# A change to a kernel

A Trainium2 kernel in raw Bass. Each change is traced through the code before it is run; then its result is given, and at the end why.

## The inputs

From the reference program:

~~~python
D_MODEL = 1024
BATCH = 1
SEQ = 256
DEPTH = 2
GRID_W = 64
CTX_LEN = 256
ATTN_HEADS = 4
ATTN_HEAD_DIM = 64
ATTN_V_DIM = 2 * ATTN_HEAD_DIM
ATTN_WIDTH = ATTN_HEADS * ATTN_V_DIM
CONV_WIDTH = D_MODEL // 4
CONV_K = 3
POOL_WIDTH = D_MODEL // 4
POOL_WINDOWS = (2, 4, 8, 16)
POOL_GROUPS = len(POOL_WINDOWS)
POOL_GROUP_DIM = POOL_WIDTH // POOL_GROUPS
MIX_WIDTH = ATTN_WIDTH + CONV_WIDTH + POOL_WIDTH
D_FF = 2816
ROPE_BASE = 10000.0
Q_BLOCK = 128
N_MOD = 9
EPS = 1e-6
COL_SIZES = (ATTN_WIDTH, ATTN_WIDTH, ATTN_WIDTH, CONV_WIDTH, CONV_WIDTH, CONV_WIDTH, POOL_WIDTH)
COL_SPLITS = tuple(int(v) for v in np.cumsum(COL_SIZES)[:-1])
IN_COLS = sum(COL_SIZES)
kernel_name = "hymba_diffattn_conv_pool_macaron_dit"
_drawn_inputs = setup_inputs
def setup_inputs(seed: int = 0) -> dict:
    key = jax.random.key(seed)
    ks = jax.random.split(key, 20)
    def n(k, shape, s):
        return jax.random.normal(k, shape, jnp.float32) * s
    return {
        "x": n(ks[0], (BATCH, SEQ, D_MODEL), 1.0),
        "c": n(ks[1], (BATCH, D_MODEL), 1.0),
        "ctx": n(ks[2], (BATCH, CTX_LEN, D_MODEL), 1.0),
        "c_ctx": n(ks[3], (D_MODEL,), 1.0),
        "norm_w": 1.0 + n(ks[4], (DEPTH, 3, D_MODEL), 0.1),
        "w_mod": n(ks[5], (DEPTH, D_MODEL, N_MOD * D_MODEL), 0.5 * D_MODEL ** -0.5),
        "b_mod": n(ks[6], (DEPTH, N_MOD * D_MODEL), 0.02),
        "ffn1_w_gu": n(ks[7], (DEPTH, D_MODEL, 2 * D_FF), D_MODEL ** -0.5),
        "ffn1_w_down": n(ks[8], (DEPTH, D_FF, D_MODEL), D_FF ** -0.5),
        "ffn2_w_gu": n(ks[9], (DEPTH, D_MODEL, 2 * D_FF), D_MODEL ** -0.5),
        "ffn2_w_down": n(ks[10], (DEPTH, D_FF, D_MODEL), D_FF ** -0.5),
        "w_in": n(ks[11], (DEPTH, D_MODEL, IN_COLS), D_MODEL ** -0.5),
        "w_out": n(ks[12], (DEPTH, MIX_WIDTH, D_MODEL), MIX_WIDTH ** -0.5),
        "q_norm_w": 1.0 + n(ks[13], (DEPTH, ATTN_HEAD_DIM), 0.1),
        "k_norm_w": 1.0 + n(ks[14], (DEPTH, ATTN_HEAD_DIM), 0.1),
        "lambda_qk": n(ks[15], (DEPTH, 4, ATTN_HEAD_DIM), 0.1),
        "subln_w": 1.0 + n(ks[16], (DEPTH, ATTN_V_DIM), 0.1),
        "conv_w": n(ks[17], (DEPTH, CONV_K, CONV_WIDTH), CONV_K ** -0.5),
        "pool_w": n(ks[18], (DEPTH, POOL_GROUPS, POOL_GROUP_DIM, POOL_GROUP_DIM), POOL_GROUP_DIM ** -0.5),
        "pool_scale": 1.0 + n(ks[19], (DEPTH, POOL_WIDTH), 0.1),
    }
def setup_inputs(seed=0):
    import zlib
    import numpy as np
    out = dict(_drawn_inputs(seed))
    spreads = {}
    factors = {'q_norm_w': 5.227, 'k_norm_w': 5.438, 'lambda_qk': 8.0, 'pool_scale': 3.214}
    for name, (base, spread) in spreads.items():
        noise = np.random.default_rng([zlib.crc32(name.encode()), seed]).standard_normal(out[name].shape)
        drawn = base * np.exp(spread * noise) if base else spread * noise
        out[name] = __import__('jax').numpy.asarray(drawn.astype(out[name].dtype))
    for name, factor in factors.items():
        out[name] = (out[name] * factor).astype(out[name].dtype)
    return out
~~~

## The kernel

This version passes the check below. Parts that the changes do not touch are left out, as marked.

~~~python
import math
from contextlib import ExitStack
import numpy as np
import concourse.bass as bass
from concourse import mybir
from concourse.alu_op_type import AluOpType as ALU
F32, F32R = mybir.dt.float32, mybir.dt.float32r
ACT = mybir.ActivationFunctionType
AX = mybir.AxisListType
P = 128
D = 1024
DC = D // P
S = 256
T = 2 * S
DEPTH = 2
F_FF = 2816
FC = F_FF // P
H = 4
DH = 64
N_MOD = 9
# ... lines 21 to 25 left out
TILES = 8
BLK = TILES * P
RING = 5
SPL = 4
GU = 2 * FC
DN = FC
HALF = DN // 2
QKB, CB, VB, OB = 8, 8, 4, 8
VQ = QKB
CQ = VQ + VB
OQ = CQ + CB
STEPS = 2 * CB
C_SLOTS = (6, 7, 0, 1, 2, 3, 4, 5)
TAIL_CHUNKS = (6, 7, 4, 5, 0, 1, 2, 3)
FFN = GU + DN
MIX = VB + QKB + CB + OB
PER_LAYER = 2 * FFN + MIX
NB = DEPTH * PER_LAYER
HN = D // 2
PAIRS = DC // 2
UNITS = DEPTH * N_MOD * 2
UC = HN // P * 2
START_UNITS = 4
# ... lines 49 to 54 left out
DN_BANKS = ((0, 1, 2, 3), (4, 6, 7, 5))
FIRST = 3
FIRST_BANKS = ((0, 1, 2), (0, 1, 2), (5, 6, 7), (0, 1, 2), (0, 1, 2), (0, 1, 2))
# ... lines 58 to 65 stand in the diff
                  ("eps", 1), ("sel", 8), ("ones", P),
                  ("qw", DEPTH), ("kw", DEPTH), ("subln", DEPTH), ("conv", DEPTH * 2 * 3),
                  ("pscale", DEPTH * 2),
                  ("cos", S), ("sin", S), ("rcnt", 2 * S), ("halves", P),
                  ("ident", P), ("poolw", DEPTH * 2 * P), ("pick", 64)):
    COLS[_name] = (_at, _n)
    _at += _n
NCOL = _at
EARLY = COLS["qw"][0]
NLAM = DEPTH * 4 * DH
def program(nc, wstream, wmod, cols, x_t, out):
    with ExitStack() as ctx:
        def sb(name, shape, dt=F32):
# ... lines 79 to 115 stand in the diff
        hidden.close()
        wm0_place = ExitStack()
        wm0 = wm0_place.enter_context(nc.sbuf_tensor("wm0", [P, PAIRS, START_UNITS, 2, HN], F32))
        wm0_rows = wm0_place.enter_context(nc.sbuf_tensor("wm0_rows", [P, HN], F32))
        lamk = wm0_place.enter_context(nc.sbuf_tensor("lamk", [P, NLAM], F32))
        lamt = wm0_place.enter_context(nc.sbuf_tensor("lamt", [P, 2, DH], F32))
        wm0_place.close()
        kq = sb("kq", [P, 8, T])
        vt = sb("vt", [P, 4, T])
        cx = sb("cx", [P, 8, T])
# ... lines 126 to 132 stand in the diff
        difT = sb("difT", [P, 2, 4, P])
        of = sb("of", [P, 4, H, P])
        pad0 = sb("pad0", [P, 2, PW])
# ... lines 136 to 145 stand in the diff
            assert i + n <= COLS[name][1]
            return K[:, a:a + n]
        cols_in = sem("cols_in")
        x_in = sem("x_in")
        raw_in = [sem(f"raw_in{i}") for i in range(RING)]
        hi_done = sem("hi_done")
        lo_done = sem("lo_done")
        block_done = sem("block_done")
# ... lines 154 to 165 left out
        mod_col = sem("mod_col")
        part_done = sem("part_done")
        h_done = sem("h_done")
        sq_done = sem("sq_done")
        ssq_done = sem("ssq_done")
        stat_done = sem("stat_done")
        ln_done = sem("ln_done")
        rstd_done = sem("rstd_done")
# ... lines 174 to 176 left out
        silu_done = sem("silu_done")
        mul_done = sem("mul_done")
        ah_done = sem("ah_done")
        al_done = sem("al_done")
# ... lines 181 to 208 left out
        pool_mm = sem("pool_mm")
        dve_step = sem("dve_step")
        lam_in = sem("lam_in")
# ... lines 212 to 223 stand in the diff
            return width(m) // S
        ADDED = DC - 1
        def staggered(m):
            return 0 < m < 5
        JOINT = DC // 2
# ... lines 229 to 232 left out
        PART0 = {0: 0, 1: 7, 2: 11, 3: 18, 5: 25}
        def h_count(m, d, s):
            late = (JOINT if m != 1 else 0) + JOINT * s
            return H0[m] + d + 1 + (late if m < 4 and d >= JOINT else 0)
# ... lines 237 to 240 left out
        def stat_count(m, s):
            return ST0[m] + 1 + (s if staggered(m) else 0)
# ... lines 243 to 270 left out
        def _(sp):
            sp.dma_start(K[:, 0:EARLY], cols[:, 0:EARLY]).then_inc(cols_in, 16)
# ... lines 273 to 280 left out
            for n in range(NB):
                if n >= RING:
                    sp.wait_ge(block_done, n - RING + 1)
                sp.dma_start(raw[:, n % RING, :], wstream[n]).then_inc(raw_in[n % RING], 16)
# ... lines 285 to 292 left out
        def _(pool):
            u0 = START_UNITS * PAIRS
            for c in range(2):
                pool.dma_start(wm[:, c, :, :].rearrange("p a n -> p (a n)"), wmod[u0 + c]).then_inc(wm_in[c], 16)
# ... lines 297 to 325 left out
        def _(act):
            def split(n):
                act.wait_ge(raw_in[n % RING], 16 * (n // RING + 1))
                if n >= SPL:
                    act.wait_ge(block_done, n - SPL + 1)
                act.activation(whi[:, n % SPL, :, :].rearrange("p a b -> p (a b)"), raw[:, n % RING, :], ACT.Copy)\
                    .then_inc(hi_done, 1)
            def split_next(n):
                if n + SPL < NB:
                    split(n + SPL)
            def silu(f, j, n0, w):
                act.wait_ge(block_done, n0 + 2 * j + 2)
                if FC * f + j >= 2:
                    act.wait_ge(mul_done, FC * f + j - 1)
                act.activation(sil[:, j % 2, 0:w], ps[:, gu_bank(f, 2 * j), 0:w], ACT.Silu).then_inc(silu_done, 1)
            def hidden_high(f, j, w):
                act.wait_ge(mul_done, FC * f + j + 1)
                act.activation(ah[:, j * T:j * T + w], af[:, j % 2, 0:w], ACT.Copy).then_inc(ah_done, 1)
            def ffn(l, st):
                f = 2 * l + (st == 2)
                n0 = PER_LAYER * l + (0 if st == 0 else FFN + MIX)
                m = 3 * l + st
                w = width(m)
                for j in range(FC):
                    split_next(n0 + 2 * j)
                    if j:
                        hidden_high(f, j - 1, w)
                    split_next(n0 + 2 * j + 1)
                    silu(f, j, n0, w)
# ... lines 355 to 392 stand in the diff
                a, b = (0, width(m)) if s is None else (s * S, s * S + S)
                q = s or 0
                if m > 0:
                    act.wait_ge(h_done, h_count(m - 1, d, q))
                elif d == 0:
                    act.wait_ge(x_in, 16)
                if d >= 2:
                    act.wait_ge(ssq_done, add_count(m, d - 2, q))
                elif m > 0:
                    act.wait_ge(stat_done, ST0[m])
                act.activation(sq[:, d % 2, a:b], h[:, d, a:b], ACT.Square).then_inc(sq_done, 1)
            def root(m, s):
                a, g = slice(s * S, (s + 1) * S), 2 * m + s + 1
                act.wait_ge(stat_done, stat_count(m, s))
                act.activation(lnv[:, a], ps[:, STAT_BANK[m], a], ACT.Ln, bias=col("eps"), scale=1.0 / D)\
                    .then_inc(ln_done, 1)
                act.wait_ge(ln_done, g)
                act.activation(rstd[:, a], lnv[:, a], ACT.Exp, scale=-0.5).then_inc(rstd_done, 1)
            def high(m, s, d):
                l, st = divmod(m, 3)
                g = xstep(m, d, s)
                act.wait_ge(xt_done, g)
                act.activation(xh[:, d, s * S:(s + 1) * S], xt[:, (g - 1) % 4, :], ACT.Identity,
                               bias=modc[:, N_MOD * l + 3 * st, d, s:s + 1]).then_inc(xh_done, 1)
            def boundary(m, n):
                for d in range(JOINT, DC):
                    square(m, d, 0)
                split(n)
                root(m, 0)
                for d in range(DC):
                    high(m, 0, d)
                    if d == 2:
                        split(n + 1)
                    if d == 5:
                        split(n + 2)
                for d in range(JOINT, DC):
                    square(m, d, 1)
                split(n + 3)
                root(m, 1)
                for d in range(DC):
                    high(m, 1, d)
            def mixer(l):
# ... lines 435 to 437 left out
                def lnexp(c):
# ... lines 439 to 442 left out
                    act.activation(lnk[:, 0:wid(c)], ps[:, stat_bank(c), 0:wid(c)], ACT.Ln, bias=col("eps"),
                                   scale=1.0 / DH).then_inc(lnk_done, 1)
# ... lines 445 to 449 left out
                for b in range(QKB):
                    split_next(n0 + b)
                    act.wait_ge(block_done, n0 + b + 1)
                    act.activation(kq[:, b, 0:wid(b)], ps[:, b % 4, 0:wid(b)], ACT.Copy).then_inc(evac, 1)
# ... lines 454 to 460 left out
                def unit_exp(k):
# ... lines 462 to 467 left out
                    for b in range(2):
                        for j in range(len(hds)):
                            keys = slice(j * wk, (j + 1) * wk)
                            ins = act.activation(prob[:, u % 2, b, keys], ps[:, 2 * (u % 2) + b, keys], ACT.Exp,
                                                 bias=nmax[:, u % 2, b, j:j + 1],
# ... lines 473 to 491 left out
                def tile_rstd(t, p):
# ... lines 493 to 505 left out
                    act.activation(rq[:, g % 2, :], lnk[:, :], ACT.Exp, scale=-0.5).then_inc(orstd, 1)
                def chunk_high(k):
                    c = TAIL_CHUNKS[k]
                    act.wait_ge(y_done, 4 * l + k + 1)
                    act.activation(xh[:, c, 0:w], cx[:, c, 0:w], ACT.Copy).then_inc(ch_done, 1)
                def tile_high(t):
                    act.wait_ge(os_done, TB[l] + t + 1)
                    act.activation(xh[:, 0:H, t * P:(t + 1) * P], of[:, t, :, :], ACT.Copy).then_inc(yh_done, 1)
# ... lines 514 to 519 left out
                act.wait_ge(block_done, n0 + CQ)
                for t in sorted(range(4), key=value_copied):
                    act.activation(vt[:, t, :], ps[:, 4 + t, :], ACT.Copy).then_inc(evac, 1)
# ... lines 523 to 543 left out
                split_next(n0 + OQ - 1)
                tile_high(0)
                tile_high(1)
                chunk_high(3)
# ... lines 548 to 570 stand in the diff
            for d in range(DC):
                square(0, d)
            split(0)
            split(1)
            root(0, 0)
            root(0, 1)
            for d in range(DC):
                high(0, 0, d)
                if d == 5:
                    split(2)
            for d in range(DC):
                high(0, 1, d)
            split(3)
            act.wait_ge(lam_red, 1)
            act.activation(lamc[:, :, 2:4], lamc[:, :, 0:2], ACT.Exp).then_inc(lam_exp, 1)
# ... lines 586 to 594 stand in the diff
            def own(ins):
                steps[0] += 1
                ins.then_inc(dve_step, 1)
                dve.wait_ge(dve_step, steps[0])
            def split(n):
                dve.wait_ge(hi_done, n + 1)
                dve.tensor_tensor(wlo[:, n % RING, :, :].rearrange("p a b -> p (a b)"), raw[:, n % RING, :],
                                  whi[:, n % SPL, :, :].rearrange("p a b -> p (a b)").bitcast(F32), ALU.subtract)\
                    .then_inc(lo_done, 1)
            def split_next(n):
                if n + SPL < NB:
                    split(n + SPL)
            def mod_pair(u, p):
# ... lines 608 to 611 left out
                for r in range(2):
                    c = 2 * p + r
                    for v in range(2):
                        sc = cs[:, 2 * c + v:2 * c + v + 1]
                        src, acc = wm[:, p % 2, r, :], macc[:, v, :]
# ... lines 617 to 624 left out
            def mod_rows_out(f):
                dve.wait_ge(mod_sum, SET_ENDS[f])
                dve.tensor_copy(mrows[:, :], ps[:, ROWS_BANK, 0:P]).then_inc(mod_rows, 1)
            def mod_columns(f):
# ... lines 629 to 631 left out
                bias = col("b_mod", u0 * UC, n * UC).rearrange("p (u j v) -> p u j v", u=n, v=2)
                flat = modc[:, :, :, :].rearrange("p a b c -> p (a b c)")[:, u0 * UC:(u0 + n) * UC]
                dve.tensor_tensor(flat.rearrange("p (u j v) -> p u j v", u=n, v=2), turned, bias, ALU.add)\
                    .then_inc(mod_col, n)
            def hidden(f, j, w):
                dve.wait_ge(silu_done, FC * f + j + 1)
                dve.tensor_tensor(af[:, j % 2, 0:w], sil[:, j % 2, 0:w], ps[:, gu_bank(f, 2 * j + 1), 0:w], ALU.mult)\
                    .then_inc(mul_done, 1)
            def hidden_low(f, j, w):
                dve.wait_ge(ah_done, FC * f + j + 1)
                dst = slice(j * T, j * T + w)
                dve.tensor_tensor(al[:, dst], af[:, j % 2, 0:w], ah[:, dst].bitcast(F32), ALU.subtract)\
                    .then_inc(al_done, 1)
            def gate_columns(m):
                l, st = divmod(m, 3)
                dve.wait_ge(mod_col, 2 * (N_MOD * l + 3 * st + 3))
                own(dve.tensor_scalar(gcol[:, m, :, :], modc[:, N_MOD * l + 3 * st + 2, :, :],
                                      1.0 if st == 1 else 0.5, None, ALU.mult))
            def update(m, d, bank, s=None):
                for v in range(streams(m + 1)) if s is None else (s,):
                    ins = dve.scalar_tensor_tensor(h[:, d, v * S:(v + 1) * S], ps[:, bank, v * S:(v + 1) * S],
                                                   gcol[:, m, d, v:v + 1], h[:, d, v * S:(v + 1) * S],
                                                   ALU.mult, ALU.add)
                ins.then_inc(h_done, 1)
            def add_square(m, d, s=None):
                a, b = (0, width(m)) if s is None else (s * S, s * S + S)
                q = s or 0
                dve.wait_ge(sq_done, sq_count(m, d, q))
                if d == 0:
                    if m > 0:
                        dve.wait_ge(stat_done, ST0[m])
                    dve.tensor_copy(ssq[:, a:b], sq[:, 0, a:b]).then_inc(ssq_done, 1)
                else:
                    dve.wait_ge(ssq_done, add_count(m, d, q) - 1)
                    dve.tensor_tensor(ssq[:, a:b], ssq[:, a:b], sq[:, d % 2, a:b], ALU.add).then_inc(ssq_done, 1)
            def scale_columns(m):
                l, st = divmod(m, 3)
                dve.wait_ge(mod_col, 2 * (N_MOD * l + 3 * st + 2))
                own(dve.scalar_tensor_tensor(
                    acol[:, m, :, :].rearrange("p a b -> p (a b)"),
                    modc[:, N_MOD * l + 3 * st + 1, :, :].rearrange("p a b -> p (a b)"), 1.0,
                    col("norm_w", m * DC * 2, DC * 2), ALU.add, ALU.mult))
# ... lines 674 to 690 left out
            def norm_stream(m, s):
                for d in range(DC):
                    scaled(m, s, d)
                    if d >= 2:
                        low(m, s, d - 2)
                low(m, s, DC - 2)
                low(m, s, DC - 1)
            def part(m, d, s, n):
                k = d - JOINT
                if m != 1:
                    dve.wait_ge(h_done, H0[m] + JOINT + k + 1)
                if s == 0 or (m != 1 and d < DC - 1):
                    dve.wait_ge(part_done, PART0[m] + JOINT * s + k + 1)
                elif m == 1:
                    dve.wait_ge(block_done, n - TAIL + k + 1)
                else:
                    dve.wait_ge(block_done, n)
            def boundary(m, n, banks):
                for d in range(JOINT, DC):
                    part(m - 1, d, 0, n)
                    update(m - 1, d, banks[0][d % 4], 0)
                    if d > JOINT:
                        add_square(m, d - 1, 0)
                split(n)
                for d in range(DC):
                    scaled(m, 0, d)
                    if d >= 2:
                        low(m, 0, d - 2)
                    if d == 3:
                        split(n + 1)
                    if d == 6:
                        split(n + 2)
                low(m, 0, DC - 2)
                low(m, 0, DC - 1)
                for d in range(JOINT, DC):
                    part(m - 1, d, 1, n)
                    update(m - 1, d, banks[1][d % 4], 1)
                    if d > JOINT:
                        add_square(m, d - 1, 1)
                split(n + 3)
                norm_stream(m, 1)
            def ffn(l, st):
# ... lines 733 to 751 left out
                hidden_low(f, FC - 1, w)
                nd = n0 + GU
                for b in range(HALF - 1):
                    split_next(nd + b)
                    mods(GU + b)
                    if nu and b == ROWS_AT[f]:
                        mod_rows_out(f)
# ... lines 759 to 819 stand in the diff
                cw = COLS["conv"][0] + (2 * l + c) * 3
                u, y = cu[:, c, 0:ns, :], sv(c)
                dve.wait_ge(evac, EV[l] + CQ + 5 + c)
                dve.wait_ge(pads_zero, 2 * l + 1)
                own(dve.tensor_tensor(u[:, :, 1:S + 1], sv(c), sv(2 + c), ALU.mult))
                own(dve.tensor_scalar(y, u[:, :, 1:S + 1], K[:, cw + 1:cw + 2], None, ALU.mult))
                own(dve.scalar_tensor_tensor(y, u[:, :, 0:S], K[:, cw:cw + 1], y, ALU.mult, ALU.add))
                own(dve.scalar_tensor_tensor(y, u[:, :, 2:S + 2], K[:, cw + 2:cw + 3], y, ALU.mult, ALU.add))
            def conv_gate(l, c):
                w = ntile(l)
                dve.wait_ge(evac, EV[l] + CQ + 7 + c)
                dve.tensor_tensor(cx[:, 4 + c, 0:w], cx[:, c, 0:w], cx[:, 4 + c, 0:w], ALU.mult).then_inc(y_done, 1)
# ... lines 832 to 837 left out
            def pool_window(l, c, k):
                ns = ntile(l) // S
                src, dst = (pad0, pad1) if k % 2 == 0 else (pad1, pad0)
# ... lines 841 to 849 left out
            def pool_end(l, c):
                ns = ntile(l) // S
                u = cx[:, 6 + c, 0:ns * S].rearrange("p (s t) -> p s t", t=S)
                dve.tensor_tensor(u, cy[:, 0:ns, :], u, ALU.subtract).then_inc(pooled_done, 1)
# ... lines 854 to 861 left out
            def rope(l, b):
# ... lines 863 to 865 left out
                dve.scalar_tensor_tensor(kq[:, b, 0:wb], kq[:, b, 0:wb], col("kw", l) if b < 4 else qws[:, l:l + 1],
                                         rq[:, b % 2, 0:wb], ALU.mult, ALU.mult).then_inc(qk_used, 1)
# ... lines 868 to 871 left out
                dve.tensor_tensor(kq[:, b, 0:S], kq[:, b, 0:S], rot[:, :], ALU.add).then_inc(qk_ready, 1)
# ... lines 873 to 886 left out
            def mixer(l):
# ... lines 888 to 930 left out
                def tile_scale(t):
# ... lines 932 to 934 left out
                    dve.scalar_tensor_tensor(flat(of[:, t, :, :]), flat(of[:, t, :, :]), lamc[:, l, 6:7],
                                             rq[:, g % 2, :], ALU.mult, ALU.mult).then_inc(os_done, 1)
# ... lines 937 to 983 left out
                split_next(n0 + OQ - 1)
                for t in range(NT[l]):
                    tile_low(t)
# ... lines 987 to 1015 stand in the diff
                add_square(0, d)
            split(0)
# ... lines 1018 to 1022 left out
            bias = col("b_mod", 0, START_UNITS * UC).rearrange("p (u j v) -> p u j v", u=START_UNITS, v=2)
            flat = modc[:, :, :, :].rearrange("p a b c -> p (a b c)")[:, 0:START_UNITS * UC]
            dve.tensor_tensor(flat.rearrange("p (u j v) -> p u j v", u=START_UNITS, v=2), turned, bias, ALU.add)\
                .then_inc(mod_col, START_UNITS)
            dve.wait_ge(mod_col, START_UNITS)
# ... lines 1028 to 1035 left out
            norm_stream(0, 1)
            split(3)
            dve.wait_ge(lam_in, 16)
            lambda_sums()
            dve.wait_ge(cols2_in, 16)
            lambda_ends()
# ... lines 1042 to 1050 stand in the diff
                pe.matmul(out_ap, hi_w, hi_x, start=start, stop=False)
                pe.matmul(out_ap, hi_w, lo_x, start=False, stop=False)
                return pe.matmul(out_ap, lo_w, hi_x, start=False, stop=stop)
            def column_block(n, bank, a, b, last=True, between=None):
                pe.wait_ge(lo_done, n + 1)
# ... lines 1056 to 1060 left out
                if last:
                    ins.then_inc(block_done, 1)
                return ins
            def first_blocks(m, n):
                for s in range(streams(m)):
                    a, b = s * S, (s + 1) * S
                    last = s == streams(m) - 1
                    for c in range(DC):
                        pe.wait_ge(xl_done, xstep(m, c, s))
                        for q in range(2):
                            if c == 0:
                                pe.wait_ge(lo_done, n + q + 1)
                            ins = three(ps[:, FIRST_BANKS[m][q], a:b], whi[:, (n + q) % SPL, c, :],
                                        wlo[:, (n + q) % RING, c, :], xh[:, c, a:b], xl[:, c, a:b],
                                        c == 0, c == DC - 1)
                            if last and c == DC - 1:
                                ins.then_inc(block_done, 1)
# ... lines 1078 to 1132 stand in the diff
                for c in range(DC):
                    if c % 2 == 0 or c == DC - 1:
                        pe.wait_ge(wm0_in[(c + 1) // 2], 16)
                    for u in range(START_UNITS):
                        ins = pe.matmul(ps[32 * u:32 * u + 2, 5, :], cs[:, 2 * c:2 * c + 2],
# ... lines 1138 to 1153 left out
            def mod_turn(f):
                pe.wait_ge(mod_rows, f + 1)
                pe.transpose(ps[:, TURN_BANK, 0:P], mrows[:, :], col("ident", 0, P)).then_inc(mod_turned, 1)
            def norm_stat(m, s=None):
                a, b = (0, width(m)) if s is None else (s * S, s * S + S)
                q = s or 0
                pe.wait_ge(ssq_done, add_count(m, ADDED - 1, q))
                pe.matmul(ps[:, STAT_BANK[m], a:b], col("ones", 0, P), ssq[:, a:b], start=True, stop=False)
                pe.wait_ge(sq_done, sq_count(m, DC - 1, q))
                pe.matmul(ps[:, STAT_BANK[m], a:b], col("ones", 0, P), sq[:, (DC - 1) % 2, a:b], start=False, stop=True)\
                    .then_inc(stat_done, 1)
            def ffn(l, st):
# ... lines 1166 to 1170 left out
                F0 = FC * f
                first_blocks(m, n0)
                for i in range(GU // 4):
                    for e in range(FIRST if i == 0 else 0, 4):
                        if e % 2 == 0 and i:
                            pe.wait_ge(mul_done, F0 + 2 * i + e // 2 - 1)
# ... lines 1177 to 1179 left out
                def down(hf, b, order, banks, a=0, z=w, first=0, final=HALF - 1, parts=0):
                    n = n0 + GU + HALF * hf + b
                    pe.wait_ge(lo_done, n + 1)
                    for r, d in order:
                        if hf == 0 and b == 0 and r == 0:
                            pe.wait_ge(mul_done, F0 + FC - (d < 2))
                        src = (2 * b + r) * T
                        ins = three(ps[:, banks[d], a:z], whi[:, n % SPL, 4 * r + d, :],
                                    wlo[:, n % RING, 4 * r + d, :], ah[:, src + a:src + z], al[:, src + a:src + z],
                                    b == first and r == 0, b == final and r == 1)
                        if r == 1 and d < parts:
                            ins.then_inc(part_done, 1)
                    return ins
                by_row = [(r, d) for r in range(2) for d in range(4)]
                by_bank = [(r, d) for d in range(4) for r in range(2)]
                pairs = [(r, d) for g in range(2) for r in range(2) for d in (2 * g, 2 * g + 1)]
                for b in range(HALF):
                    pe.wait_ge(al_done, F0 + 2 * b + 2)
                    down(0, b, pairs if b == 0 else by_row, DN_BANKS[0]).then_inc(block_done, 1)
                    if nu == GU // 4 and b in (1, 5):
                        mod_sums(f, u0 + nu - 2 + b // 4)
                    if f == 0 and b == 8:
                        mod_sums(f, LATE_UNIT)
                    if nu and b == ROWS_AT[f] + 1:
                        mod_turn(f)
# ... lines 1205 to 1210 stand in the diff
                pe.wait_ge(h_done, H0[m] + JOINT)
                for b in range(main, HALF - 1):
                    down(1, b, by_row, DN_BANKS[0], 0, S, first=main)
                down(1, HALF - 1, by_bank, DN_BANKS[0], 0, S, first=main, parts=4)
                pe.wait_ge(h_done, H0[m] + 2 * JOINT)
                for b in range(main, HALF - 1):
                    down(1, b, by_row, DN_BANKS[1], S, T, first=main).then_inc(block_done, 1)
                    if b == main:
                        norm_stat(m + 1, 0)
                down(1, HALF - 1, by_bank, DN_BANKS[1], S, T, first=main, parts=3).then_inc(block_done, 1)
            def mixer(l):
# ... lines 1222 to 1240 left out
                def value_block(b):
                    n = n0 + VQ + b
                    pe.wait_ge(lo_done, n + 1)
# ... lines 1244 to 1250 left out
                    ins.then_inc(block_done, 1)
                us = units(l)
                def scores(k):
# ... lines 1254 to 1259 left out
                    for j, hd in enumerate(hds):
                        for b in range(2):
                            rows = slice(DH * b, DH * b + DH)
# ... lines 1263 to 1303 left out
                def half_block(p):
                    j, half = divmod(p, 2)
                    n = n0 + CQ + j
                    if half == 0:
                        pe.wait_ge(lo_done, n + 1)
# ... lines 1309 to 1314 left out
                    order = TAIL_CHUNKS if j == CB - 1 else range(DC)
# ... lines 1316 to 1318 left out
                    if half == 1:
                        ins.then_inc(block_done, 1)
                    elif j == CB - 1:
                        ins.then_inc(x_free, 1)
                def out_part(d, chunks, a, b, start=False, stop=False, last=False):
                    n = n0 + OQ + d
                    pe.wait_ge(lo_done, n + 1)
# ... lines 1326 to 1328 left out
                    if last:
                        ins.then_inc(block_done, 1)
# ... lines 1331 to 1362 left out
                for d in range(FIRST):
                    out_part(d, TAIL_CHUNKS[3:4], 0, w)
                pe.wait_ge(yl_done, TB[l] + NT[l])
                for d in range(FIRST):
                    out_part(d, range(4), w - S, w, stop=True, last=True)
                column_block(n0 + OQ + 3, 3, 0, w)
                if l == 1:
# ... lines 1370 to 1375 stand in the diff
                        if s == 1:
                            pe.wait_ge(h_done, h_count(m, d - 4, 0))
                        half = column_block(n0 + OQ + d, OUT_BANKS[s][d % 4], s * S, (s + 1) * S, last=False)
                        half.then_inc(block_done if s else part_done, 1)
                        if s == 1 and d == JOINT:
                            norm_stat(m + 1, 0)
            pe.wait_ge(cols_in, 16)
            norm_stat(0)
            mod_start()
# ... lines 1385 to 1393 stand in the diff
    a = a.transpose(3, 0, 2, 1, 4)
    return a.reshape(-1, P, BLK)
def kernel(x, c, ctx, c_ctx, norm_w, w_mod, b_mod, ffn1_w_gu, ffn1_w_down, ffn2_w_gu, ffn2_w_down,
# ... lines 1397 to 1467 left out
~~~

## The check

Each version is built for the chip and then run in the instruction-level simulator with its race detector on. The run must end, and the outputs must be finite and agree with the reference within bounds. A version can fail by a data race, a semaphore race, a deadlock, NaN or inf, wrong values, a read of memory that it has not written, or a refusal by the build. The simulator fills memory that was never written with NaN and refuses most reads of bytes that still belong to an earlier tile.

## Change 1, to the kernel above

~~~diff
--- before.py
+++ after.py
@@ -58,8 +58,6 @@
 STAT_BANK = (4, 3, 4, 3, 3, 4)
 OUT_BANKS = ((4, 5, 6, 7), (0, 1, 2, 3))
 TAIL = 4
-XW = S + 2
-XROW = T + 16
 COLS = {}
 _at = 0
 for _name, _n in (("c", DC * 2), ("norm_w", DEPTH * 3 * DC * 2), ("b_mod", DEPTH * N_MOD * DC * 2),
@@ -79,37 +77,9 @@
             return ctx.enter_context(nc.sbuf_tensor(name, shape, dt))
         def sem(name):
             return ctx.enter_context(nc.semaphore(name))
-        ring = ExitStack()
-        raw = ring.enter_context(nc.sbuf_tensor("raw", [P, RING, BLK], F32))
-        ring.close()
-        wlo = sb("wlo", [P, RING, TILES, P], F32R)
-        whi = sb("whi", [P, SPL, TILES, P], F32R)
-        h = sb("h", [P, DC, T])
-        xh = sb("xh", [P, DC, XROW], F32R)
-        xl = sb("xl", [P, DC, XROW], F32R)
-        xh32 = xh[:, :, :].bitcast(F32)
-        wm = sb("wm", [P, 2, 2, HN])
-        K = sb("K", [P, NCOL])
-        cs = sb("cs", [P, DC * 2])
         modc = sb("modc", [P, DEPTH * N_MOD, DC, 2])
         acol = sb("acol", [P, DEPTH * 3, DC, 2])
         gcol = sb("gcol", [P, DEPTH * 3, DC, 2])
-        lamc = sb("lamc", [P, DEPTH, 8])
-        qws = sb("qws", [P, 16])
-        mrows = sb("mrows", [P, P])
-        srow = sb("srow", [P, 2, 2, 8])
-        shared_a = sb("shared_a", [P, 3 * T])
-        macc = shared_a[:, 0:2 * HN].rearrange("p (v n) -> p v n", v=2)
-        sq = shared_a[:, 0:2 * T].rearrange("p (a t) -> p a t", a=2)
-        ssq = shared_a[:, 2 * T:3 * T]
-        shared_b = sb("shared_b", [P, 4 * T])
-        sil = shared_b[:, 0:2 * T].rearrange("p (a t) -> p a t", a=2)
-        af = shared_b[:, 2 * T:4 * T].rearrange("p (a t) -> p a t", a=2)
-        lnv = shared_b[:, 0:T]
-        rstd = shared_b[:, T:2 * T]
-        xt = shared_b[:, 2 * T:4 * T].rearrange("p (a t) -> p a t", a=4)
-        rstd_last = shared_b[:, T + S:2 * T]
-        gu_last = af[:, :, S:T]
         hidden = ExitStack()
         ah = hidden.enter_context(nc.sbuf_tensor("ah", [P, FC * T], F32R))
         al = hidden.enter_context(nc.sbuf_tensor("al", [P, FC * T], F32R))
@@ -126,7 +96,6 @@
         sqk = sb("sqk", [P, 2, T])
         lnk = sb("lnk", [P, T])
         rq = sb("rq", [P, 2, T])
-        shf = sb("shf", [P, S])
         rot = sb("rot", [P, S])
         prob = sb("prob", [P, 2, 2, T])
         att = sb("att", [P, 3, T])
@@ -136,10 +105,36 @@
         pad1 = sb("pad1", [P, 2, PW])
         cu = sb("cu", [P, 2, 2, S + 2])
         cy = sb("cy", [P, 2, S])
+        ring = ExitStack()
+        raw = ring.enter_context(nc.sbuf_tensor("raw", [P, RING, BLK], F32))
+        ring.close()
+        wlo = sb("wlo", [P, RING, TILES, P], F32R)
+        whi = sb("whi", [P, SPL, TILES, P], F32R)
+        h = sb("h", [P, DC, T])
+        xh = sb("xh", [P, DC, T], F32R)
+        xl = sb("xl", [P, DC, T], F32R)
+        xh32 = xh[:, :, :].bitcast(F32)
+        wm = sb("wm", [P, 2, 2, HN])
+        K = sb("K", [P, NCOL])
+        cs = sb("cs", [P, DC * 2])
+        lamc = sb("lamc", [P, DEPTH, 8])
+        qws = sb("qws", [P, 16])
+        mrows = sb("mrows", [P, P])
+        shared_a = sb("shared_a", [P, 3 * T])
+        macc = shared_a[:, 0:2 * HN].rearrange("p (v n) -> p v n", v=2)
+        sq = shared_a[:, 0:2 * T].rearrange("p (a t) -> p a t", a=2)
+        ssq = shared_a[:, 2 * T:3 * T]
+        shared_b = sb("shared_b", [P, 4 * T])
+        sil = shared_b[:, 0:2 * T].rearrange("p (a t) -> p a t", a=2)
+        af = shared_b[:, 2 * T:4 * T].rearrange("p (a t) -> p a t", a=2)
+        lnv = shared_b[:, 0:T]
+        rstd = shared_b[:, T:2 * T]
+        xt = shared_b[:, 2 * T:4 * T].rearrange("p (a t) -> p a t", a=4)
         nmax = sb("nmax", [P, 2, 2, 2])
         lsum = sb("lsum", [P, 2, 2, 2])
         linv = sb("linv", [P, 2, 2, 2])
         nlin = sb("nlin", [P, 2, 2])
+        shf = sb("shf", [P, S])
         ps = ctx.enter_context(nc.psum_tensor("ps", [P, 8, T], F32))
         def col(name, i=0, n=1):
             a = COLS[name][0] + i
@@ -212,12 +207,6 @@
         lam_red = sem("lam_red")
         lam_exp = sem("lam_exp")
         out_sem = sem("out_sem")
-        shift_hi = sem("shift_hi")
-        shift_lo = sem("shift_lo")
-        ha_hi = sem("ha_hi")
-        ha_lo = sem("ha_lo")
-        gu_scaled = sem("gu_scaled")
-        srow_done = sem("srow_done")
         def width(m):
             return T if m < 5 else S
         def streams(m):
@@ -355,38 +344,18 @@
                 hidden_high(f, FC - 1, w)
                 for b in range(HALF):
                     split_next(n0 + GU + b)
-                for d in range(JOINT):
-                    square(m + 1, d)
-                ln_exp_tables()
+                if m + 1 < 6:
+                    for d in range(JOINT):
+                        square(m + 1, d)
+                    ln_exp_tables()
                 nd = n0 + GU + HALF
                 for b in range(HALF - TAIL):
                     split_next(nd + b)
-                boundary(m + 1, nd + HALF)
-            def high_last(d):
-                act.wait_ge(h_done, h_count(4, d, 0))
-                act.activation(xh[:, d, S:T], h[:, d, 0:S], ACT.Identity, scale=acol[:, 5, d, 0:1]).then_inc(ha_hi, 1)
-            def ffn_last():
-                f, w = 3, S
-                F0 = FC * f
-                n0 = PER_LAYER + FFN + MIX
-                for j in range(FC):
-                    split_next(n0 + 2 * j)
-                    if j:
-                        hidden_high(f, j - 1, w)
-                    b = 2 * j % 4
-                    act.wait_ge(block_done, n0 + 2 * j + 2)
-                    if j >= 2:
-                        act.wait_ge(mul_done, F0 + j - 1)
-                    act.activation(srow[:, j % 2, :, 0:1], ps[:, b:b + 2, S:S + 1], ACT.Copy).then_inc(srow_done, 1)
-                    split_next(n0 + 2 * j + 1)
-                    act.wait_ge(gu_scaled, j + 1)
-                    act.wait_ge(srow_done, j + 1)
-                    act.wait_ge(mul_done, F0 + j - 1)
-                    act.activation(sil[:, j % 2, 0:w], gu_last[:, 0, :], ACT.Silu, bias=srow[:, j % 2, 0, 0:1])\
-                        .then_inc(silu_done, 1)
-                hidden_high(f, FC - 1, w)
-                for b in range(DN - TAIL):
-                    split_next(n0 + GU + b)
+                if m + 1 < 6:
+                    boundary(m + 1, nd + HALF)
+                else:
+                    for b in range(HALF - TAIL, HALF):
+                        split_next(nd + b)
             def ln_exp_tables():
                 act.preload_act_table_set("natural_log_exp_and_others")
             def square(m, d, s=None):
@@ -548,23 +517,18 @@
                 for t in range(2, NT[l]):
                     tile_high(t)
                 m = 3 * l + 2
+                for d in range(JOINT):
+                    split_next(n0 + OQ + d)
+                    square(m, d)
                 if l == 0:
-                    for d in range(JOINT):
+                    boundary(m, n0 + OQ + OB)
+                else:
+                    for d in range(JOINT, DC):
                         split_next(n0 + OQ + d)
                         square(m, d)
-                    boundary(m, n0 + OQ + OB)
-                else:
-                    act.wait_ge(mod_col, UNITS)
-                    act.activation(xh[:, :, T:T + 2], modc[:, N_MOD + 6, :, :], ACT.Copy).then_inc(shift_hi, 1)
+                    root(m, 0)
                     for d in range(DC):
-                        split_next(n0 + OQ + d)
-                        high_last(d)
-                        square(m, d)
-                    act.wait_ge(stat_done, stat_count(m, 0))
-                    act.activation(lnv[:, 0:S], ps[:, STAT_BANK[m], 0:S], ACT.Ln, bias=col("eps"), scale=1.0 / D)\
-                        .then_inc(ln_done, 1)
-                    act.wait_ge(ln_done, 2 * m + 1)
-                    act.activation(rstd_last, lnv[:, 0:S], ACT.Exp, scale=-0.5).then_inc(rstd_done, 1)
+                        high(m, 0, d)
             act.wait_ge(cols_in, 16)
             act.activation(cs[:, :], col("c", 0, DC * 2), ACT.Silu).then_inc(cs_done, 1)
             ln_exp_tables()
@@ -586,9 +550,7 @@
             for l in range(DEPTH):
                 ffn(l, 0)
                 mixer(l)
-                if l == 0:
-                    ffn(l, 2)
-            ffn_last()
+                ffn(l, 2)
         @block.vector
         def _(dve):
             steps = [0]
@@ -759,61 +721,31 @@
                 if nu:
                     mod_columns(f)
                 gate_columns(m)
-                scale_columns(m + 1)
+                if m + 1 < 6:
+                    scale_columns(m + 1)
                 split_next(nd + HALF - 1)
                 dve.wait_ge(block_done, nd + HALF)
                 for d in range(JOINT):
                     update(m, d, DN_BANKS[0][d])
-                    if d:
+                    if m + 1 < 6 and d:
                         add_square(m + 1, d - 1)
-                add_square(m + 1, JOINT - 1)
+                if m + 1 < 6:
+                    add_square(m + 1, JOINT - 1)
                 nd += HALF
                 for b in range(HALF - TAIL):
                     split_next(nd + b)
-                dve.wait_ge(block_done, nd + HALF - TAIL)
-                for d in range(JOINT, DC):
-                    update(m, d, DN_BANKS[1][d % 4])
-                boundary(m + 1, nd + HALF, DN_BANKS)
-            def low_last(d):
-                dve.wait_ge(ha_hi, d + 1)
-                dve.scalar_tensor_tensor(xl[:, d, S:T], h[:, d, 0:S], acol[:, 5, d, 0:1],
-                                         xh[:, d, S:T].bitcast(F32), ALU.mult, ALU.subtract).then_inc(ha_lo, 1)
-            def ffn_last():
-                f, m, w = 3, 5, S
-                F0 = FC * f
-                n0 = PER_LAYER + FFN + MIX
-                rows = rstd_last.rearrange("p (o t) -> p o t", o=1).broadcast_to([P, 2, S])
-                gate_columns(m)
-                for j in range(FC):
-                    split_next(n0 + 2 * j)
-                    if j:
-                        hidden_low(f, j - 1, w)
-                    b = 2 * j % 4
-                    if j == 0:
-                        dve.wait_ge(rstd_done, 2 * m + 1)
-                    dve.wait_ge(srow_done, j + 1)
-                    dve.tensor_tensor(gu_last, ps[:, b:b + 2, 0:S], rows, ALU.mult).then_inc(gu_scaled, 1)
-                    split_next(n0 + 2 * j + 1)
-                    dve.wait_ge(gu_scaled, j + 1)
-                    dve.wait_ge(silu_done, F0 + j + 1)
-                    dve.scalar_tensor_tensor(af[:, j % 2, 0:w], gu_last[:, 1, :], srow[:, j % 2, 1, 0:1],
-                                             sil[:, j % 2, 0:w], ALU.add, ALU.mult).then_inc(mul_done, 1)
-                hidden_low(f, FC - 1, w)
-                nd = n0 + GU
-                for b in range(HALF):
-                    split_next(nd + b)
-                dve.wait_ge(block_done, nd + HALF)
-                for d in range(JOINT):
-                    update(m, d, DN_BANKS[1][d])
-                nd += HALF
-                for b in range(HALF - TAIL):
-                    split_next(nd + b)
-                for d in range(JOINT, DC):
-                    if d < DC - 1:
-                        dve.wait_ge(part_done, PART0[m] + d - JOINT + 1)
-                    else:
-                        dve.wait_ge(block_done, nd + HALF)
-                    update(m, d, DN_BANKS[0][d % 4])
+                if m + 1 < 6:
+                    dve.wait_ge(block_done, nd + HALF - TAIL)
+                    for d in range(JOINT, DC):
+                        update(m, d, DN_BANKS[1][d % 4])
+                    boundary(m + 1, nd + HALF, DN_BANKS)
+                else:
+                    for d in range(JOINT, DC):
+                        if d < DC - 1:
+                            dve.wait_ge(part_done, PART0[m] + d - JOINT + 1)
+                        else:
+                            dve.wait_ge(block_done, nd + HALF)
+                        update(m, d, DN_BANKS[1][d % 4])
             def conv_sum(l, c):
                 ns = ntile(l) // S
                 sv = lambda j: cx[:, j, 0:ns * S].rearrange("p (s t) -> p s t", t=S)
@@ -987,29 +919,23 @@
                 m = 3 * l + 1
                 gate_columns(m)
                 scale_columns(m + 1)
+                for d in range(JOINT):
+                    split_next(n0 + OQ + d)
+                    dve.wait_ge(block_done, n0 + OQ + d + 1)
+                    update(m, d, d)
+                    if d:
+                        add_square(m + 1, d - 1)
+                add_square(m + 1, JOINT - 1)
                 if l == 0:
-                    for d in range(JOINT):
+                    boundary(m + 1, n0 + OQ + OB, OUT_BANKS)
+                else:
+                    for d in range(JOINT, DC):
                         split_next(n0 + OQ + d)
                         dve.wait_ge(block_done, n0 + OQ + d + 1)
-                        update(m, d, d)
-                        if d:
+                        update(m, d, d % 4)
+                        if d > JOINT:
                             add_square(m + 1, d - 1)
-                    add_square(m + 1, JOINT - 1)
-                    boundary(m + 1, n0 + OQ + OB, OUT_BANKS)
-                    return
-                dve.wait_ge(shift_hi, 1)
-                dve.tensor_tensor(xl[:, :, T:T + 2], modc[:, N_MOD + 6, :, :], xh[:, :, T:T + 2].bitcast(F32),
-                                  ALU.subtract).then_inc(shift_lo, 1)
-                for d in range(DC):
-                    dve.wait_ge(block_done, n0 + OQ + d + 1)
-                    update(m, d, d % 4)
-                    if d:
-                        low_last(d - 1)
-                        add_square(m + 1, d - 1)
-                    if d < DC - 1:
-                        split_next(n0 + OQ + d)
-                low_last(DC - 1)
-                split_next(n0 + OQ + DC - 1)
+                    norm_stream(m + 1, 0)
             dve.wait_ge(cols_in, 16)
             dve.memset(ps[:, 5, :], 0.0).then_inc(rows_zero, 1)
             for d in range(ADDED):
@@ -1042,9 +968,7 @@
             for l in range(DEPTH):
                 ffn(l, 0)
                 mixer(l)
-                if l == 0:
-                    ffn(l, 2)
-            ffn_last()
+                ffn(l, 2)
         @block.tensor
         def _(pe):
             def three(out_ap, hi_w, lo_w, hi_x, lo_x, start, stop):
@@ -1078,55 +1002,6 @@
                     if staggered(m) and s == 0:
                         norm_stat(m, 1)
                     column_block(n + 2, FIRST_BANKS[m][2], a, b, last)
-            def chunk_last(n, bank, c):
-                return three(ps[:, bank, 0:XW], whi[:, n % SPL, c, :], wlo[:, n % RING, c, :],
-                             xh[:, c, S:S + XW], xl[:, c, S:S + XW], c == 0, c == DC - 1)
-            def ffn_last():
-                f, m, w = 3, 5, S
-                n0 = PER_LAYER + FFN + MIX
-                pe.wait_ge(shift_lo, 1)
-                for q in range(FIRST):
-                    pe.wait_ge(lo_done, n0 + q + 1)
-                for c in range(DC):
-                    if c == DC - 1:
-                        norm_stat(m)
-                    pe.wait_ge(ha_lo, c + 1)
-                    if c == 0:
-                        pe.wait_ge(h_done, h_count(4, JOINT + FIRST - 1, 0))
-                    for q in range(FIRST):
-                        ins = chunk_last(n0 + q, q, c)
-                        if c == DC - 1:
-                            ins.then_inc(block_done, 1)
-                pe.wait_ge(h_done, h_count(4, DC - 1, 0))
-                for b in range(FIRST, GU):
-                    if b % 2 == 0:
-                        pe.wait_ge(gu_scaled, b // 2 - 1)
-                    pe.wait_ge(lo_done, n0 + b + 1)
-                    for c in range(DC):
-                        ins = chunk_last(n0 + b, b % 4, c)
-                    ins.then_inc(block_done, 1)
-                def down(hf, b, order, parts=0):
-                    n = n0 + GU + HALF * hf + b
-                    banks = DN_BANKS[1 - hf]
-                    pe.wait_ge(lo_done, n + 1)
-                    for r, d in order:
-                        src = (2 * b + r) * T
-                        ins = three(ps[:, banks[d], 0:w], whi[:, n % SPL, 4 * r + d, :],
-                                    wlo[:, n % RING, 4 * r + d, :], ah[:, src:src + w], al[:, src:src + w],
-                                    b == 0 and r == 0, b == HALF - 1 and r == 1)
-                        if r == 1 and d < parts:
-                            ins.then_inc(part_done, 1)
-                    ins.then_inc(block_done, 1)
-                by_row = [(r, d) for r in range(2) for d in range(4)]
-                by_bank = [(r, d) for d in range(4) for r in range(2)]
-                pe.wait_ge(rstd_done, 2 * m + 1)
-                for b in range(HALF):
-                    pe.wait_ge(al_done, FC * f + 2 * b + 2)
-                    down(0, b, by_row)
-                pe.wait_ge(gu_scaled, FC)
-                for b in range(HALF - 1):
-                    down(1, b, by_row)
-                down(1, HALF - 1, by_bank, parts=3)
             def mod_start():
                 pe.wait_ge(cs_done, 1)
                 pe.wait_ge(rows_zero, 1)
@@ -1205,6 +1080,11 @@
                 if nu:
                     pe.wait_ge(mod_col, SET_ENDS[f])
                     pe.wait_ge(mod_rows, f + 1)
+                if not staggered(m + 1):
+                    for b in range(HALF - 1):
+                        down(1, b, by_row, DN_BANKS[1]).then_inc(block_done, 1)
+                    down(1, HALF - 1, by_bank, DN_BANKS[1], parts=3).then_inc(block_done, 1)
+                    return
                 main = HALF - TAIL
                 for b in range(main):
                     down(1, b, by_row, DN_BANKS[1], final=main - 1).then_inc(block_done, 1)
@@ -1370,6 +1250,7 @@
                     for d in range(JOINT, OB):
                         pe.wait_ge(h_done, h_count(m, d - 4, 0))
                         column_block(n0 + OQ + d, d % 4, 0, w)
+                    norm_stat(m + 1)
                     return
                 for s in range(2):
                     for d in range(JOINT, OB):
@@ -1385,9 +1266,7 @@
             for l in range(DEPTH):
                 ffn(l, 0)
                 mixer(l)
-                if l == 0:
-                    ffn(l, 2)
-            ffn_last()
+                ffn(l, 2)
 def blocks_of(w, rows_per_block, col_chunks):
     k, n = w.shape
     a = w.reshape(k // (rows_per_block * P), rows_per_block, P, n // (col_chunks * P), col_chunks * P)
~~~

### Trace

1. The hunks in order.
 - Constants: `XW` and `XROW` go.
 - SBUF: `modc`, `acol`, `gcol` now stand before `hidden`. `raw`, `wlo`, `whi`, `h`, `xh`, `xl`, `wm`, `K`, `shared_a`, `shared_b` and the small tensors move behind `cy`. `shf` moves from between `rq` and `rot` to behind `nlin`. `xh` and `xl` shrink to T columns. `srow` and two views go.
 - Semaphores: six go (`shift_hi`, `shift_lo`, `ha_hi`, `ha_lo`, `gu_scaled`, `srow_done`).
 - ScalarE: `high_last` and `ffn_last` go, `ffn` gets `m + 1 < 6` guards, and the end of mixer 1 uses `square`, `root` and `high`.
 - VectorE: `low_last` and `ffn_last` go, with the same guards, and `norm_stream(m + 1, 0)` for layer 1.
 - TensorE: `chunk_last` and `ffn_last` go. `ffn` gets an unstaggered branch, and mixer 1 gets `norm_stat(m + 1)`.

2. Removed semaphores. Does any printed wait on them remain? Waits on `gu_scaled`, `ha_hi`, `ha_lo`, `shift_*` and `srow_done` stood in the removed functions and in the removed mixer lines. None is left in the printed text. Closed there.

3. Last FFN, m = 5, w = 256. PE: `staggered(6)` is false, so eleven blocks run on `DN_BANKS[1]` = (4, 6, 7, 5) with `parts=3`. That gives three `part_done` increments, d = 0, 1, 2, then `block_done`.
 DVE waits for `PART0[5] + 1..3` = 26, 27, 28 for d = 4, 5, 6 and for `block_done` at d = 7, then reads `DN_BANKS[1][d % 4]`. Earlier parts come in sevens from the printed code: m = 0 gives 4 + 3, m = 1 gives 4, m = 2 gives 7, m = 3 gives 7, total 25. This agrees with `PART0[5]: 25`. The group's `first=0` and `final=HALF-1` start and stop each bank once. `update(5, ...)` has `streams(6)`; `width(6)` is S, one stream presumably, though its body is left out. Closed on the counts.

4. End of mixer 1. DVE updates d = 0..7 from bank `d % 4`, each after `block_done` of n0+OQ+d+1. PE writes bank `d % 4` again only after `h_done` of d - 4. The squares and adds use parity `d % 2`: `square` waits for `ssq_done` of d - 2, and `add_square` waits for `sq_done`. `norm_stat(5)` waits for `add_count(5, 6)` before its first matmul and for `sq_count(5, 7)` before its second; both write bank 4, which the output blocks do not use here. `root(5, 0)` waits for `stat_count(5, 0)` = ST0[5] + 1. No cycle shows; `xstep`, `scaled` and `low` are left out.

5. SBUF placement. In the kernel `raw` is closed before `wlo` opens, so a closed tensor's bytes are given to the next one. `hidden` works the same way: `ah` and `al` are [P, 22 * 512] fp32-sized, 45,056 B each, 90,112 B in all, and `hidden.close()` comes before `wm0` and `kq`. Before the change everything that outlives this overlay stood below `hidden`. Now persistent tensors stand above it. Is what lies between `kq` and `cy` at least 90,112 B?
 kq 16,384; vt 8,192 (24,576); cx 16,384 (40,960); sqk 4,096 (45,056); lnk 2,048 (47,104); rq 4,096 (51,200); rot 1,024 (52,224); prob 8,192 (60,416); att 6,144 (66,560); difT 4,096 (70,656); of 8,192 (78,848); cu 4,128 (82,976); cy 2,048 (85,024). The pads add 2 * 2 * PW * 4 = 16 * PW.
 Reaching 90,112 takes PW >= 318. PW's definition is left out.

6. Can PW be bounded from the passing version? Its total without the overlay: raw/wlo 20,480; whi 16,384; h 16,384; xh and xl 2 * 16,896 = 33,792; wm 8,192; K 2,415 columns = 9,660; cs 64; modc 1,152; acol and gcol 768; lamc 64; qws 64; mrows 512; srow 128; shared_a 6,144; shared_b 8,192. The sum is 121,980 B.
 Its overlay ran to 85,024 + 1,024 (`shf`) + 112 (`nmax` to `nlin`) + 16 * PW = 86,160 + 16 * PW. The Trainium skill's SBUF page gives 224 KiB less 16 KiB of descriptor scratch, 212,992 B. So 208,140 + 16 * PW <= 212,992, and PW <= 303.
 The span up to `cy` is then at most 85,024 + 4,848 = 89,872 B, 240 B short of `al`'s end. With PW = 272 (S + 16) it is 89,376 B, 736 B short. Padding to 32 B adds only a few bytes. With `shf` still inside, 1,024 B more would have covered it for PW = 272.

7. Space of the new layout at PW = 272: 1,920 + 89,376 + 20,480 + 16,384 + 16,384 + 32,768 + 8,192 + 9,660 + 704 + 14,336 + 112 + 1,024 = 211,340 B, under 212,992. The build has room.

8. So the first bytes of `raw` and `wlo` slot 0 are the last bytes of `al`: at PW = 272, 184 elements, columns 328..511 of hidden chunk j = 21. Are they live together? With w = T, `hidden_low(0, 21)` writes `al[:, 21*512 : 22*512]`, all of it.
 f = 0, n0 = 0. Block 45 uses slot 45 % 5 = 0. DVE's `split(45)` comes from `split_next(41)`, before `hidden_low(f, FC - 1, w)`. DVE then overwrites `wlo[:, 0]` tile 0 and some of tile 1, while block 45 is still to be used.
 PE reads block 45 in `down(0, 1, ...)` after `al_done` >= F0 + 4 and `lo_done` >= 46. Block 44 added `mul_done` >= 22. The write follows `mul_done` 22 through `ah_done` 22 and is announced by `al_done` 22, which PE asks for only at b = 10. Nothing orders that DVE write against PE's read of `wlo` slot 0.

9. The DMA side. Block 50 goes to raw slot 0 after `block_done` >= 46. That is not ordered by `al_done` 22 either, so the DMA write and `hidden_low`'s write of the same bytes race too. Later, `lo_done` >= 51 for block 50 puts raw/wlo 50's data in `al` before PE reads chunk 21 at b = 10 (block 54). Even a lucky order leaves weight remnants in place of the low half, or wrong low weights in block 45.

10. Does the startup overlay reach it sooner? wm0 65,536 + 2,048 + 2,048 + 512 = 70,144 B, below 89,376, so no. The first contact is at the end of the first FFN's gate/up phase. Only m = 5, with w = 256, keeps its live columns of chunk 21 below the overlap.

11. Weighing. The control changes close on their printed counts. The placement does not: `al`'s tail shares bytes with `wlo` slot 0 and no semaphore separates `hidden_low(0, 21)` from PE's block 45 and SP's DMA 50. That is met in the first FFN, before any output is compared. Wrong values would follow, but the detector should meet the unordered accesses first. What remains uncertain is PW, bounded here through the space limit. The forecast is a data race.

Verdict before the run: it fails with a data race (chance of passing: 6 in 100).

### Result

The version failed with a data race.

~~~text
RaceCondition: Single-core race (core 0)
WRITE(al) without proper synchronization with prior op READ(wlo) which is PE instruction #1265, but this WRITE is only synchronized with PE instructions through #1238.
Prior Instruction I-8103 :  PE Matmult out=[dt.float32@ps_set:[[4096, 128], [1, 512]]] in=[dt.float32r@ah_set+1024:[[11264, 128], [1, 512]], dt.float32r@wlo_set:[[5120, 128], [1, 128]]] start_tensor_calc=False stop_tensor_calc=False tile_size=(128, 128) tile_position=(0, 0) 
Current Instruction I-3766 : DVE TensorTensor wait:S[ah_done]>=22 out=[dt.float32r@al_set+10752:[[11264, 128], [1, 512]]] in=[dt.float32@shared_b_set+1536:[[2048, 128], [1, 512]], dt.float32@ah_set+10752:[[11264, 128], [1, 512]]] op=AluOpType.subtract  update:S[al_done]++1
~~~

## Trying a fix

Step 8 found it: `al_set+10752` is chunk 21 of `hidden_low`, and `ah_set+1024` marks chunk 2, so the `wlo` read is block 45 in slot 0. Moving `shf` behind `nlin` left the overlay short. Its place before `rot` restores 1,024 B below `raw`.

~~~diff
--- before.py
+++ after.py
@@ -97,4 +97,5 @@
         lnk = sb("lnk", [P, T])
         rq = sb("rq", [P, 2, T])
+        shf = sb("shf", [P, S])
         rot = sb("rot", [P, S])
         prob = sb("prob", [P, 2, 2, T])
@@ -135,5 +136,4 @@
         linv = sb("linv", [P, 2, 2, 2])
         nlin = sb("nlin", [P, 2, 2])
-        shf = sb("shf", [P, S])
         ps = ctx.enter_context(nc.psum_tensor("ps", [P, 8, T], F32))
         def col(name, i=0, n=1):
~~~

The span from `kq` to `cy` becomes 86,048 + 16 * PW bytes. It reaches the 90,112 of `ah` and `al` once PW is at least 254, and a pad row likely holds at least S = 256 values. At PW = 272 it is 90,400. The space total does not change, and `shf` returns to its earlier overlay place. A second fault in the restored last FFN could still show, but its counts closed in the trace. Chance of passing: 90 in 100.

The patched version passed the check.

The run confirms that returning `shf` to its place before `rot` ends the overlap in the simulator; the patched version was not run on a chip. It cures the fault by separate bytes, with no added wait, and gives up only the move of `shf`. That PW is at least 254 rests on a left-out line (step 5); the forecast called it only likely. Placing `raw` and `wlo` alone before `hidden` again would not mend it by the code: `whi` would then follow `cy`, and the same tail of `al` would fall on `whi` slot 0.

## Why change 1 failed

Two buffers may share bytes only where no shared byte is written through one while a later instruction still needs the value that the other has there, and where a write of such a byte is ordered against the other accesses to it. The rule follows from the code, and the Trainium skill's overview calls unsynced concurrent access a real hazard. Before the change `raw`, `wlo` and the other long-lived buffers stood ahead of `hidden`, so `al` could reach only startup and mixer buffers. By the code a chip is harmed as well: block 50's data lands in `al` before chunk 21 is read (not run).

The trace in hindsight. Steps 5, 6 and 8 decided it: the 85,024 B sum, the bound PW <= 303, and slot 0 shared with block 45. One remark is false: step 3 says that the body of `width` is left out, but the diff prints `return T if m < 5 else S`, so `width(6)` is S and `streams(6)` is 1, as the step presumed. The recounted totals 121,980, 208,140, 89,872, 211,340 and 70,144 agree. PW = 272 was a guess from S + 16 on a left-out line, and the patched version's pass does not fix its value. Step 8's `split_next(41)` on VectorE rests on left-out lines, and step 4 rests on unprinted bodies for `xstep`, `scaled` and `low`; the patched version's pass supports the control changes. Step 9's DMA race was not the one reported; the patched version passed the race check.

To carry over. When long-lived buffers are moved behind a scope that was closed early so its bytes can be reused, add up in bytes whether the buffers in between still cover the whole closed scope; moving even a 1,024 B tensor such as `shf` out of it can uncover the tail.
